# A change to a kernel

A Trainium2 kernel in Tile. Each change is traced through the code before it is run; then its result is given, and at the end why.

## The inputs

From the reference program:

~~~python
D_MODEL = 2048
BATCH = 1
SEQ = 256
DEPTH = 2
C_A = 512
H_B = 16
HEAD_DIM = 64
C_B = H_B * HEAD_DIM
C_C = 512
POOL_WINDOWS = (2, 4, 8, 16)
N_POOL_GROUPS = len(POOL_WINDOWS)
C_G = C_C // N_POOL_GROUPS
MIX_WIDTH = C_A + C_B + C_C
IN_WIDTH = 2 * C_A + 3 * C_B + C_C
CONV_WIDTH = 31
CONV_HALF = CONV_WIDTH // 2
DILATED_PATTERNS = ((128, 1), (512, 4), (2048, 16))
ATTN_BLOCK = 64
ROT_DIM = HEAD_DIM // 4
ROPE_THETA = 500000.0
FFN_HIDDEN = int(math.ceil((8 * D_MODEL / 3) / 256) * 256)
EPS = 1e-6
NEG = -1e30
kernel_name = "hybrid_conv_dilatedattn_pool_encoder"
_drawn_inputs = setup_inputs
def setup_inputs(seed: int = 0) -> dict:
    key = jax.random.key(seed)
    ks = jax.random.split(key, 20)
    f32 = jnp.float32
    def nrm(k, shape, scale):
        return jax.random.normal(k, shape, f32) * scale
    def gain(k, shape):
        return 1.0 + 0.05 * jax.random.normal(k, shape, f32)
    return {
        "x": jax.random.normal(ks[0], (BATCH, SEQ, D_MODEL), f32),
        "w_in": nrm(ks[1], (DEPTH, D_MODEL, IN_WIDTH), D_MODEL ** -0.5),
        "conv_w": nrm(ks[2], (DEPTH, CONV_WIDTH, C_A), CONV_WIDTH ** -0.5),
        "conv_b": nrm(ks[3], (DEPTH, C_A), 0.02),
        "conv_ln_g": gain(ks[4], (DEPTH, C_A)),
        "conv_ln_b": nrm(ks[5], (DEPTH, C_A), 0.02),
        "pool_w": nrm(ks[6], (DEPTH, N_POOL_GROUPS, C_G, C_G), C_G ** -0.5),
        "pool_scale": gain(ks[7], (DEPTH, C_C)),
        "g_mix": gain(ks[8], (DEPTH, MIX_WIDTH)),
        "w_out": nrm(ks[9], (DEPTH, MIX_WIDTH, D_MODEL), MIX_WIDTH ** -0.5),
        "g_pre_mix": gain(ks[10], (DEPTH, D_MODEL)),
        "g_post_mix": gain(ks[11], (DEPTH, D_MODEL)),
        "g_pre_ffn": gain(ks[12], (DEPTH, D_MODEL)),
        "g_post_ffn": gain(ks[13], (DEPTH, D_MODEL)),
        "w_gate": nrm(ks[14], (DEPTH, D_MODEL, FFN_HIDDEN), D_MODEL ** -0.5),
        "w_up": nrm(ks[15], (DEPTH, D_MODEL, FFN_HIDDEN), D_MODEL ** -0.5),
        "w_down": nrm(ks[16], (DEPTH, FFN_HIDDEN, D_MODEL), FFN_HIDDEN ** -0.5),
    }
def setup_inputs(seed=0):
    import zlib
    import numpy as np
    out = dict(_drawn_inputs(seed))
    spreads = {}
    factors = {'conv_ln_b': 4.083}
    for name, (base, spread) in spreads.items():
        noise = np.random.default_rng([zlib.crc32(name.encode()), seed]).standard_normal(out[name].shape)
        drawn = base * np.exp(spread * noise) if base else spread * noise
        out[name] = __import__('jax').numpy.asarray(drawn.astype(out[name].dtype))
    for name, factor in factors.items():
        out[name] = (out[name] * factor).astype(out[name].dtype)
    return out
~~~

## The kernel

This version passes the check below.

~~~python
from contextlib import ExitStack
import concourse.bass as bass
import concourse.tile as tile
from concourse import mybir
from concourse._compat import with_exitstack
F32 = mybir.dt.float32
F32R = mybir.dt.float32r
AF = mybir.ActivationFunctionType
ALU = mybir.AluOpType
AX = mybir.AxisListType
P = 128
S = 256
NT = S // P
D = 2048
KD = D // P
DEPTH = 2
C_A = 512
C_B = 1024
HALF_B = C_B // 2
HD = 64
ROT = 16
NHH = HALF_B // HD
FFN = 5632
CW = 31
CPAD = CW // 2
EPS = 1e-6
NB = 512
WIN_POOL = (2, 4, 8, 16)
LAG = 4
AHEAD = 3
RING = 8
RAW = 5
WARM = 3
@with_exitstack
def hybrid_encoder_kernel(
    ctx: ExitStack,
    tc: tile.TileContext,
    x, w_in, conv_w, conv_b, conv_ln_g, conv_ln_b, pool_w, pool_scale, g_mix,
    w_out, g_pre_mix, g_post_mix, g_pre_ffn, g_post_ffn, w_gate, w_up, w_down,
    c_ident, c_mask, c_rope, c_pool, out,
):
    nc = tc.nc
    ctx.enter_context(tc.manual_schedule())
    cst = ctx.enter_context(tc.tile_pool(name="cst", bufs=1))
    xp = ctx.enter_context(tc.tile_pool(name="xp", bufs=1))
    s4 = ctx.enter_context(tc.tile_pool(name="s4", bufs=22))
    s2 = ctx.enter_context(tc.tile_pool(name="s2", bufs=4))
    sm = ctx.enter_context(tc.tile_pool(name="sm", bufs=4))
    rawp = ctx.enter_context(tc.tile_pool(name="rawp", bufs=RAW))
    hlp = ctx.enter_context(tc.tile_pool(name="hlp", bufs=RING))
    acc0 = ctx.enter_context(tc.tile_pool(name="acc0", bufs=2, space=bass.MemoryType.PSUM))
    acc1 = ctx.enter_context(tc.tile_pool(name="acc1", bufs=2, space=bass.MemoryType.PSUM))
    trp = ctx.enter_context(tc.tile_pool(name="trp", bufs=2, space=bass.MemoryType.PSUM))
    scp = ctx.enter_context(tc.tile_pool(name="scp", bufs=1, space=bass.MemoryType.PSUM))
    pop = ctx.enter_context(tc.tile_pool(name="pop", bufs=1, space=bass.MemoryType.PSUM))
    accp = (acc0, acc1)
    class Job:
        def __init__(self, w, c0, kts, stat, done):
            self.w, self.c0, self.kts, self.stat, self.done = w, c0, kts, stat, done
            self.ps = [None, None]
    groups = []
    segments = []
    def add_jobs(jobs):
        for job in jobs:
            n = len(job.kts)
            for i in range(0, n, 2):
                groups.append((job, i))
    raw_t = {}
    hl_t = {}
    ptr = {"dma": 0, "prep": 0}
    def emit_dma(g):
        job, i = groups[g]
        k0 = job.kts[i][0]
        assert job.kts[i + 1][0] == k0 + 1
        t = rawp.tile([P, 2, NB], F32, tag="raw", name="raw")
        nc.sync.dma_start(
            t,
            job.w[k0 * P : (k0 + 2) * P, job.c0 : job.c0 + NB].rearrange(
                "(k p) n -> p k n", p=P
            ),
        )
        raw_t[g] = t
    def emit_prep(g):
        raw = raw_t.pop(g)
        hl = hlp.tile([P, 2, 2, NB], F32R, tag="hl", name="hl")
        if g == 0:
            nc.vector.tensor_copy(hl[:, 0], raw)
        else:
            nc.scalar.activation(hl[:, 0], raw, AF.Copy)
        nc.vector.tensor_tensor(hl[:, 1], raw, hl[:, 0].bitcast(F32), ALU.subtract)
        hl_t[g] = hl
    def pump(limit, tail):
        while ptr["prep"] < min(limit, len(groups)) and ptr["prep"] < tail + RING:
            while ptr["dma"] < min(ptr["prep"] + RAW, len(groups)):
                emit_dma(ptr["dma"])
                ptr["dma"] += 1
            emit_prep(ptr["prep"])
            ptr["prep"] += 1
    def emit_mm(g, t):
        job, i = groups[g]
        n = len(job.kts)
        if i == 0:
            job.ps[t] = accp[t].tile([P, NB], F32, tag=f"acc{t}", name=f"acc{t}")
        ps = job.ps[t]
        hl = hl_t[g]
        for j in range(2):
            xh, xl = job.stat(t, job.kts[i + j][1])
            first = i + j == 0
            last = i + j == n - 1
            nc.tensor.matmul(ps, xh, hl[:, 0, j], start=first, stop=False)
            nc.tensor.matmul(ps, xh, hl[:, 1, j], start=False, stop=False)
            nc.tensor.matmul(ps, xl, hl[:, 0, j], start=False, stop=last)
        if t == 1:
            hl_t.pop(g)
        if i + 2 >= n:
            job.ps[t] = None
            job.done(t, ps)
    tasks = []
    clock = {"step": 0}
    def spawn(gen, delay=0):
        tasks.append([clock["step"] + delay, gen])
    def run_tasks():
        i = 0
        while i < len(tasks):
            due, gen = tasks[i]
            if due <= clock["step"]:
                try:
                    w = next(gen)
                    tasks[i][0] = clock["step"] + (w or 1)
                except StopIteration:
                    tasks.pop(i)
                    continue
            i += 1
        clock["step"] += 1
    def rsqrt_mean(ss, n, cols, name):
        tot = ss
        if cols > 1:
            tot = sm.tile([P, 1], F32, tag="tot", name="tot")
            nc.vector.tensor_reduce(tot, ss, AX.X, ALU.add)
        ms = sm.tile([P, 1], F32, tag="ms", name="ms")
        nc.gpsimd.tensor_scalar(ms, tot, 1.0 / n, EPS, ALU.mult, ALU.add)
        rs = sm.tile([P, 1], F32, tag=name, name=name)
        nc.gpsimd.tensor_tensor(rs, ms, half_neg, ALU.pow)
        return rs
    def sumsq(dst, src):
        junk = s2.tile([P, NB], mybir.dt.bfloat16, tag="junk", name="junk", bufs=1)
        nc.scalar.activation(junk, src, AF.Square, accum_out=dst)
    def transpose4(srcs, dst, gcol):
        pst = trp.tile([P, 4, P], F32, tag="tr", name="tr")
        for j in range(4):
            nc.tensor.transpose(pst[:, j], srcs[j], ident)
        if gcol is None:
            nc.scalar.activation(dst[:, 0], pst, AF.Copy)
            nc.vector.tensor_tensor(dst[:, 1], pst, dst[:, 0].bitcast(F32), ALU.subtract)
        else:
            for j in range(4):
                g = gT[:, gcol + j : gcol + j + 1]
                nc.scalar.activation(dst[:, 0, j], pst[:, j], AF.Copy, scale=g)
            for j in range(4):
                g = gT[:, gcol + j : gcol + j + 1]
                nc.vector.scalar_tensor_tensor(
                    dst[:, 1, j], pst[:, j], g, dst[:, 0, j].bitcast(F32),
                    ALU.mult, ALU.subtract,
                )
    def blocks4(ap):
        return [ap[:, j * P : (j + 1) * P] for j in range(4)]
    def hl_tile(name):
        return s4.tile([P, 2, 4, P], F32R, tag="s4", name=name)
    def buf4(name, shape=(P, NT, NB)):
        return s4.tile(list(shape), F32, tag="s4", name=name)
    xT = {}
    yT = {}
    fT = {}
    rs_in = {}
    def stat_of(store):
        def stat(t, k):
            tl = store[t, k // 4]
            return tl[:, 0, k % 4], tl[:, 1, k % 4]
        return stat
    def xT_first(t, b):
        d = hl_tile("xT")
        transpose4(blocks4(xt[t, b]), d, 4 * b)
        xT[t, b] = d
    outs = {}
    oss = {}
    gpost = {}
    gpre = {}
    xg = {}
    def load_gain(src, l, dst):
        for h in range(2):
            g = s4.tile([P, 2, NB], F32, tag="s4", name="gain")
            nc.sync.dma_start(
                g, src[l, h * 1024 : (h + 1) * 1024].rearrange("(a n) -> a n", a=2)
                .partition_broadcast(P)
            )
            dst[h] = g
    def out_chunk_final(t, n):
        o = outs[n][:, t]
        if n == 0:
            oss[t] = sm.tile([P, 4], F32, tag=f"oss{t}", name="oss")
        sumsq(oss[t][:, n : n + 1], o)
        if n < 3:
            gain_chunk(t, n)
    def gain_chunk(t, n, eng=nc.gpsimd):
        o = outs[n][:, t]
        eng.tensor_tensor(o, o, gpost[n // 2][:, n % 2], ALU.mult)
    rs_post = {}
    def residual_scale(t):
        rs_post[t] = rsqrt_mean(oss[t], D, 4, f"rsp{t}")
    def x_update(t, n):
        nc.vector.scalar_tensor_tensor(
            xt[t, n], outs[n][:, t], rs_post[t], xt[t, n], ALU.mult, ALU.add
        )
    def x_gain(t, n, eng):
        g = s2.tile([P, NB], F32, tag="s2", name="xg")
        eng.tensor_tensor(g, xt[t, n], gpre[n // 2][:, n % 2], ALU.mult)
        xg[t, n] = g
    def x_store(t, n):
        nc.sync.dma_start(
            out[0, t * P : (t + 1) * P, n * NB : (n + 1) * NB], xt[t, n]
        )
    def xT_next(t, n):
        d = hl_tile("xT")
        transpose4(blocks4(xg.pop((t, n))), d, None)
        xT[t, n] = d
    ssx = {}
    def pre_sumsq(t, ns):
        if 0 in ns:
            ssx[t] = sm.tile([P, 4], F32, tag="ssx", name="ssx")
        for n in ns:
            sumsq(ssx[t][:, n : n + 1], xt[t, n])
    def pre_scale(t):
        ss = ssx[t]
        rs_in[t] = rsqrt_mean(ss, D, 4, f"rsin{t}")
    def mixer_jobs(l):
        st = {}
        bc = {}
        def load_layer():
            lnp = s4.tile([P, 2, NB], F32, tag="s4", name="lnp")
            nc.sync.dma_start(lnp[:, 0], conv_ln_g[l].partition_broadcast(P))
            nc.sync.dma_start(lnp[:, 1], conv_ln_b[l].partition_broadcast(P))
            pq = s4.tile([P, 2, NB], F32, tag="s4", name="pq")
            psc = pq[:, 0]
            nc.sync.dma_start(psc, pool_scale[l].partition_broadcast(P))
            pw = pq[:, 1].rearrange("p (g d) -> p g d", g=4)
            nc.sync.dma_start(pw, pool_w[l].rearrange("g c d -> c g d"))
            pm = []
            for t in range(NT):
                m = s4.tile([P, 4, S], F32, tag="s4", name="pm")
                nc.sync.dma_start(m, c_pool[:, t * P : (t + 1) * P].rearrange("g p s -> p g s"))
                pm.append(m)
            bc.update(lnp=lnp, psc=psc, pw=pw, pm=pm)
        def gate_done(t, ps):
            if t == 0:
                st["sig"] = buf4("sig")
            nc.scalar.activation(st["sig"][:, t], ps, AF.Sigmoid, scale=rs_in[t])
        def a_done(t, ps):
            if t == 0:
                st["h"] = buf4("h")
                st["hT"] = buf4("hT", (P, 4, S))
            nc.vector.scalar_tensor_tensor(
                st["h"][:, t], ps, rs_in[t], st["sig"][:, t], ALU.mult, ALU.mult
            )
            spawn(a_transpose(t), 2)
        def a_transpose(t):
            pst = trp.tile([P, 4, P], F32, tag="tr", name="tr")
            for j in range(4):
                nc.tensor.transpose(pst[:, j], st["h"][:, t, j * P : (j + 1) * P], ident)
            nc.scalar.activation(
                st["hT"][:, :, t * P : (t + 1) * P], pst, AF.Copy
            )
            if t == NT - 1:
                spawn(conv_task(), 1)
            return
            yield
        def conv_task():
            acc = buf4("cacc", (P, 4, S))
            n = 0
            for k in [CPAD] + [k for k in range(CW) if k != CPAD]:
                lo, hi = max(0, CPAD - k), min(S, S + CPAD - k)
                for c in range(4):
                    w = cwT[:, c, l * CW + k : l * CW + k + 1]
                    src = st["hT"][:, c, lo + k - CPAD : hi + k - CPAD]
                    if k == CPAD:
                        b = gT[:, G_CB + l * 4 + c : G_CB + l * 4 + c + 1]
                        nc.vector.tensor_scalar(acc[:, c], src, w, b, ALU.mult, ALU.add)
                    else:
                        nc.vector.scalar_tensor_tensor(
                            acc[:, c, lo:hi], src, w, acc[:, c, lo:hi], ALU.mult, ALU.add
                        )
                    n += 1
                    if n % 7 in (0, 3):
                        yield
            yA = buf4("yA")
            st["yA"] = yA
            for t in range(NT):
                yield 2
                pst = trp.tile([P, 4, P], F32, tag="tr", name="tr")
                for c in range(4):
                    nc.tensor.transpose(pst[:, c], acc[:, c, t * P : (t + 1) * P], ident)
                yield
                bs = sm.tile([P, 6], F32, tag="bs", name="bs")
                nc.vector.bn_stats(bs, pst.rearrange("p a b -> p (a b)"))
                mv = sm.tile([P, 2], F32, tag="mv", name="mv")
                nc.vector.bn_aggr(mv, bs)
                ve = sm.tile([P, 1], F32, tag="ve", name="ve")
                nc.gpsimd.tensor_scalar(ve, mv[:, 1:2], EPS, None, ALU.add)
                rstd = sm.tile([P, 1], F32, tag="rstd", name="rstd")
                nc.gpsimd.tensor_tensor(rstd, ve, half_neg, ALU.pow)
                yield
                y = yA[:, t]
                nc.vector.tensor_scalar(
                    y, pst.rearrange("p a b -> p (a b)"), mv[:, 0:1], rstd,
                    ALU.subtract, ALU.mult,
                )
                nc.gpsimd.tensor_tensor(y, y, bc["lnp"][:, 0], ALU.mult)
                nc.gpsimd.tensor_tensor(y, y, bc["lnp"][:, 1], ALU.add)
            yield 1
            for t in range(NT):
                nc.scalar.activation(yA[:, t], yA[:, t], AF.Silu)
            for t in range(NT):
                y = yA[:, t]
                ss = sm.tile([P, 1], F32, tag="ssA", name="ssA")
                sumsq(ss, y)
                rs = rsqrt_mean(ss, C_A, 1, "rsA")
                yield
                nc.scalar.activation(y, y, AF.Copy, scale=rs)
                yield
                d = hl_tile("yTA")
                transpose4(blocks4(y), d, G_MX + l * KD)
                yT[t, 0] = d
        def pool_done(t, ps):
            if t == 0:
                st["u"] = buf4("u")
            nc.scalar.activation(st["u"][:, t], ps, AF.Copy, scale=rs_in[t])
            if t == NT - 1:
                spawn(pool_task(), 2)
        def pool_task():
            pT = buf4("pT", (P, 4, S))
            for hf in range(2):
                pst = trp.tile([P, 2, S], F32, tag="tr", name="tr")
                for gi in range(2):
                    g = 2 * hf + gi
                    for t in range(NT):
                        nc.tensor.matmul(
                            pst[:, gi], st["u"][:, t, g * P : (g + 1) * P],
                            bc["pm"][t][:, g], start=t == 0, stop=t == NT - 1,
                        )
                nc.scalar.activation(pT[:, 2 * hf : 2 * hf + 2], pst, AF.Copy)
                yield
            yC = buf4("yC")
            yield
            for t in range(NT):
                pst = trp.tile([P, 4, P], F32, tag="tr", name="tr")
                for g in range(4):
                    nc.tensor.matmul(
                        pst[:, g], pT[:, g, t * P : (t + 1) * P], bc["pw"][:, g],
                        start=True, stop=True,
                    )
                y = yC[:, t]
                nc.vector.tensor_tensor(
                    y, pst.rearrange("p a b -> p (a b)"), bc["psc"], ALU.mult
                )
                ss = sm.tile([P, 1], F32, tag="ssC", name="ssC")
                sumsq(ss, y)
                rs = rsqrt_mean(ss, C_A, 1, "rsC")
                yield 2
                nc.scalar.activation(y, y, AF.Copy, scale=rs)
                yield
                d = hl_tile("yTC")
                transpose4(blocks4(y), d, G_MX + l * KD + 12)
                yT[t, 3] = d
        ysq = {}
        def qk_done(which, hf):
            def done(t, ps):
                if t == 0:
                    st[which, hf] = buf4(which)
                    st[which + "T", hf] = [
                        s4.tile([P, 4, S], F32R, tag="s4", name=which + "T") for _ in range(2)
                    ]
                z = st[which, hf][:, t]
                nc.scalar.activation(z, ps, AF.Copy, scale=rs_in[t])
                zr = z.rearrange("p (h e) -> p h e", e=HD)[:, :, :ROT]
                tab = sm.tile([P, 2, NHH, ROT], F32, tag="rtmp", name="rtmp", bufs=1)
                for c in range(2):
                    cb = rope[:, t, c].unsqueeze(1).to_broadcast([P, NHH, ROT])
                    nc.gpsimd.tensor_tensor(tab[:, c], zr, cb, ALU.mult)
                hr = ROT // 2
                nc.gpsimd.tensor_tensor(
                    zr[:, :, :hr], tab[:, 0, :, :hr], tab[:, 1, :, hr:], ALU.subtract
                )
                nc.gpsimd.tensor_tensor(
                    zr[:, :, hr:], tab[:, 0, :, hr:], tab[:, 1, :, :hr], ALU.add
                )
                spawn(qk_transpose(which, hf, t), 3)
            return done
        def qk_transpose(which, hf, t):
            pst = trp.tile([P, 4, P], F32, tag="tr", name="tr")
            for j in range(4):
                nc.tensor.transpose(
                    pst[:, j], st[which, hf][:, t, j * P : (j + 1) * P], ident
                )
            hi, lo = (a[:, :, t * P : (t + 1) * P] for a in st[which + "T", hf])
            nc.scalar.activation(hi, pst, AF.Copy)
            nc.vector.tensor_tensor(lo, pst, hi.bitcast(F32), ALU.subtract)
            return
            yield
        def v_done(hf):
            def done(t, ps):
                if t == 0:
                    st["v", hf] = buf4("v")
                nc.scalar.activation(st["v", hf][:, t], ps, AF.Copy, scale=rs_in[t])
            return done
        def head_task(hf, h):
            qT, kT, v = st["qT", hf], st["kT", hf], st["v", hf]
            pr, r0 = h // 2, (h % 2) * HD
            if h == 0:
                st["yB", hf] = buf4("yB")
            if h % 4 == 0:
                st["den", hf, h // 4] = sm.tile([P, NT, 4], F32, tag="den", name="den")
            den = st["den", hf, h // 4]
            sc = scp.tile([P, NT, S], F32, tag="sc", name="sc")
            pt = s2.tile([P, NT, S], F32, tag="s2", name="pt")
            mx = sm.tile([P, NT], F32, tag="mx", name="mx")
            for t in range(NT):
                for i, (a, b) in enumerate(((0, 0), (0, 1), (1, 0))):
                    nc.tensor.matmul(
                        sc[:, t], qT[a][r0 : r0 + HD, pr, t * P : (t + 1) * P],
                        kT[b][r0 : r0 + HD, pr], start=i == 0, stop=i == 2,
                    )
            for t in range(NT):
                nc.vector.tensor_tensor_reduce(
                    pt[:, t], sc[:, t], mask[:, t], 1.0, -3.0e38, ALU.add, ALU.max,
                    accum_out=mx[:, t : t + 1],
                )
            nmx = sm.tile([P, NT], F32, tag="nmx", name="nmx")
            nc.gpsimd.tensor_scalar(nmx, mx, -(HD ** -0.5), None, ALU.mult)
            yield
            for t in range(NT):
                nc.scalar.activation(
                    pt[:, t], pt[:, t], AF.Exp, bias=nmx[:, t : t + 1], scale=HD ** -0.5,
                    accum_out=den[:, t, h % 4 : h % 4 + 1],
                )
            yield
            pst = trp.tile([P, NT, S], F32, tag="tr", name="tr")
            for kt in range(NT):
                for t in range(NT):
                    nc.tensor.transpose(
                        pst[:, kt, t * P : (t + 1) * P], pt[:, t, kt * P : (kt + 1) * P], ident
                    )
            pT = s2.tile([P, NT, S], F32, tag="s2", name="pT")
            nc.scalar.activation(pT, pst, AF.Copy)
            yield 2
            if h % 4 == 0:
                st["po", hf] = pop.tile([P, NT, 4, HD], F32, tag="po", name="po")
            po = st["po", hf]
            for t in range(NT):
                for kt in range(NT):
                    nc.tensor.matmul(
                        po[:, t, h % 4], pT[:, kt, t * P : (t + 1) * P],
                        v[:, kt, h * HD : (h + 1) * HD], start=kt == 0, stop=kt == NT - 1,
                    )
            if h % 4 == 3:
                q4 = h // 4
                rden = sm.tile([P, NT, 4], F32, tag="rden", name="rden")
                nc.vector.reciprocal(rden, den)
                for t in range(NT):
                    nc.vector.tensor_tensor(
                        st["yB", hf][:, t, q4 * 256 : (q4 + 1) * 256].rearrange(
                            "p (h e) -> p h e", e=HD
                        ),
                        po[:, t],
                        rden[:, t].unsqueeze(2).to_broadcast([P, 4, HD]),
                        ALU.mult,
                    )
                if q4 == 1:
                    spawn(yB_task(hf), 2)
        def yB_task(hf):
            for t in range(NT):
                if hf == 0:
                    ysq[t] = sm.tile([P, 2], F32, tag=f"ysq{t}", name="ysq")
                y = st["yB", hf][:, t]
                sumsq(ysq[t][:, hf : hf + 1], y)
                d = hl_tile("yTB")
                transpose4(blocks4(y), d, G_MX + l * KD + 4 + 4 * hf)
                yT[t, 1 + hf] = d
                if hf == 1:
                    rs_b[t] = rsqrt_mean(ysq[t], C_B, 2, f"rsB{t}")
                yield
        rs_b = {}
        def attn_task(hf, pace):
            for h in range(NHH):
                spawn(head_task(hf, h))
                yield pace[h % len(pace)]
        def v_last(hf, pace):
            base = v_done(hf)
            def done(t, ps):
                base(t, ps)
                if t == NT - 1:
                    spawn(attn_task(hf, pace), 1)
            return done
        def k_last(hf, pace):
            base = qk_done("k", hf)
            def done(t, ps):
                base(t, ps)
                if t == NT - 1:
                    spawn(attn_task(hf, pace), 5)
            return done
        kin = [(k, k) for k in range(KD)]
        sx = stat_of(xT)
        q0, k0, v0, p0 = 1024, 2048, 3072, 4096
        wl = w_in[l]
        jobs = [
            Job(wl, C_A, kin, sx, gate_done),
            Job(wl, 0, kin, sx, a_done),
            Job(wl, p0, kin, sx, pool_done),
            Job(wl, q0, kin, sx, qk_done("q", 0)),
            Job(wl, k0, kin, sx, qk_done("k", 0)),
            Job(wl, v0, kin, sx, v_last(0, (2,))),
            Job(wl, q0 + HALF_B, kin, sx, qk_done("q", 1)),
            Job(wl, k0 + HALF_B, kin, sx, k_last(1, (1, 2))),
            Job(wl, v0 + HALF_B, kin, sx, v_done(1)),
        ]
        sy = stat_of(yT)
        def ac_done(n):
            def done(t, ps):
                if t == 0:
                    outs[n] = buf4("out")
                nc.scalar.activation(outs[n][:, t], ps, AF.Copy)
            return done
        def b_done(n):
            def done(t, ps):
                o = outs[n][:, t]
                nc.vector.scalar_tensor_tensor(o, ps, rs_b[t], o, ALU.mult, ALU.add)
                out_chunk_final(t, n)
            return done
        ac = [(k, k) for k in (12, 13, 14, 15, 0, 1, 2, 3)]
        bb = [(k, k) for k in range(4, 12)]
        for n in range(4):
            jobs.append(Job(w_out[l], n * NB, ac, sy, ac_done(n)))
        for n in range(4):
            jobs.append(Job(w_out[l], n * NB, bb, sy, b_done(n)))
        return jobs, load_layer
    def ffn_jobs(l):
        sx = stat_of(xT)
        kin = [(k, k) for k in range(KD)]
        sg = {}
        jobs = []
        parts = ((0, 1, 2, 3), (4, 5, 6, 7), (8, 9, 10))
        def gate_done(t, ps):
            sg[t] = s2.tile([P, NB], F32, tag="s2", name="sg")
            nc.scalar.activation(sg[t], ps, AF.Silu, scale=rs_in[t])
        def up_done(c):
            def done(t, ps):
                f = sg.pop(t)
                nc.vector.scalar_tensor_tensor(f, ps, rs_in[t], f, ALU.mult, ALU.mult)
                def tr():
                    d = hl_tile("fT")
                    transpose4(blocks4(f), d, None)
                    fT[t, c] = d
                    return
                    yield
                spawn(tr(), 1)
            return done
        def stat_f(c0):
            def stat(t, k):
                tl = fT[t, c0 + k // 4]
                return tl[:, 0, k % 4], tl[:, 1, k % 4]
            return stat
        def down_done(pi, n):
            def done(t, ps):
                if pi == 0 and t == 0:
                    outs[n] = buf4("out")
                o = outs[n][:, t]
                if pi == 0:
                    nc.scalar.activation(o, ps, AF.Copy)
                else:
                    nc.vector.tensor_tensor(o, ps, o, ALU.add)
                if pi == len(parts) - 1:
                    out_chunk_final(t, n)
            return done
        for pi, cs in enumerate(parts):
            for c in cs:
                jobs.append(Job(w_gate[l], c * NB, kin, sx, gate_done))
                jobs.append(Job(w_up[l], c * NB, kin, sx, up_done(c)))
            kts = [(cs[0] * 4 + k, k) for k in range(4 * len(cs))]
            for n in range(4):
                jobs.append(Job(w_down[l], n * NB, kts, stat_f(cs[0]), down_done(pi, n)))
        return jobs
    seg_info = []
    for l in range(DEPTH):
        jobs, load_layer = mixer_jobs(l)
        a = len(groups)
        add_jobs(jobs)
        seg_info.append(
            (a, len(groups), load_layer, (g_post_mix, l), (g_pre_ffn, l))
        )
        a = len(groups)
        add_jobs(ffn_jobs(l))
        nxt = (g_pre_mix, l + 1) if l + 1 < DEPTH else None
        seg_info.append((a, len(groups), None, (g_post_ffn, l), nxt))
    warm = s2.tile([P, NB], F32, tag="s2", name="warm")
    nc.vector.memset(warm, 0.0)
    tbl = cst.tile([P, 1], F32, name="tbl")
    nc.gpsimd.memset(tbl, 0.0)
    nc.scalar.activation(tbl, tbl, AF.Sigmoid)
    wps = scp.tile([P, NB], F32, tag="sc", name="wps")
    for i in range(WARM):
        nc.tensor.matmul(wps, warm[:, :P], warm, start=True, stop=True)
    half_neg = cst.tile([P, 1], F32, name="half_neg")
    nc.gpsimd.memset(half_neg, -0.5)
    xt = {}
    for t in range(NT):
        for n in range(4):
            xt[t, n] = xp.tile([P, NB], F32, tag=f"x{t}{n}", name=f"x{t}{n}")
    def load_x(t, n):
        nc.sync.dma_start(
            xt[t, n], x[0, t * P : (t + 1) * P, n * NB : (n + 1) * NB]
        )
    ident = cst.tile([P, P], F32, name="ident")
    g0row = s2.tile([P, P], F32, tag="s2", name="g0row")
    nc.sync.dma_start(ident, c_ident)
    nc.scalar.dma_start(g0row[:KD], g_pre_mix[0].rearrange("(k p) -> k p", p=P))
    for n in range(4):
        for t in range(NT):
            load_x(t, n)
            g = 2 * n + t
            if g < RAW:
                emit_dma(g)
    ptr["dma"] = RAW
    G_MX, G_CB, NG = KD, KD + DEPTH * KD, KD + DEPTH * KD + DEPTH * 4
    gT = cst.tile([P, NG], F32, name="gT")
    cwT = cst.tile([P, 4, DEPTH * CW], F32, name="cwT")
    mask = cst.tile([P, NT, S], F32, name="mask")
    rope = cst.tile([P, NT, 2, ROT], F32, name="rope")
    def setup_gains():
        pst = trp.tile([P, 4, P], F32, tag="tr", name="tr")
        nc.tensor.transpose(pst[:, 0, :KD], g0row[:KD], ident[:KD, :KD])
        nc.vector.tensor_copy(gT[:, :KD], pst[:, 0, :KD])
    rows = {}
    def load_setup():
        grow = s2.tile([P, P], F32, tag="s2", name="grow")
        cwrow = s2.tile([P, C_A], F32, tag="s2", name="cwrow")
        nc.sync.dma_start(grow[: DEPTH * KD], g_mix.rearrange("l (k p) -> (l k) p", p=P))
        nc.sync.dma_start(
            grow[DEPTH * KD : DEPTH * (KD + 4)], conv_b.rearrange("l (k p) -> (l k) p", p=P)
        )
        nc.sync.dma_start(cwrow[: DEPTH * CW], conv_w.rearrange("l k c -> (l k) c"))
        nc.sync.dma_start(rope, c_rope.rearrange("(t p) c r -> p t c r", p=P))
        nc.sync.dma_start(mask, c_mask.rearrange("(t p) k -> p t k", p=P))
        rows.update(grow=grow, cwrow=cwrow)
    def setup_rest():
        grow = rows["grow"]
        m = DEPTH * (KD + 4)
        pst = trp.tile([P, 4, P], F32, tag="tr", name="tr")
        nc.tensor.transpose(pst[:, 0, :m], grow[:m], ident[:m, :m])
        nc.vector.tensor_copy(gT[:, KD:NG], pst[:, 0, :m])
    def setup_conv():
        cwrow = rows["cwrow"]
        pst = trp.tile([P, 4, P], F32, tag="tr", name="tr")
        n = DEPTH * CW
        for c in range(4):
            nc.tensor.transpose(pst[:, c, :n], cwrow[:n, c * P : (c + 1) * P], ident[:n, :n])
        nc.vector.tensor_copy(cwT, pst[:, :, :n])
    setup_gains()
    for si, (g0, g1, load_layer, post, pre) in enumerate(seg_info):
        n = g1 - g0
        first_seg = si == 0
        last_seg = si == len(seg_info) - 1
        p1 = g0
        if first_seg:
            pump(g0 + 1, g0)
            xT_first(0, 0)
            xT_first(1, 0)
            pump(g0 + 2, g0)
        for s in range(n + LAG):
            t0 = g0 + s
            t1 = t0 - (1 if first_seg and s < 12 else LAG)
            if 7 <= s < n - 1:
                pump(t0 + 1 + AHEAD, p1)
            if s == n - 22:
                load_gain(*post, gpost)
                if pre is not None:
                    load_gain(*pre, gpre)
            if not last_seg and s == n + LAG - 1:
                xT_next(0, 0)
            if s < n:
                emit_mm(t0, 0)
            if s == n - 1:
                residual_scale(0)
            while p1 < g1 and p1 <= t1:
                emit_mm(p1, 1)
                p1 += 1
            if s == n - 1:
                if last_seg:
                    gain_chunk(0, 3, nc.vector)
                    for c in range(4):
                        x_update(0, c)
                        x_store(0, c)
                else:
                    gain_chunk(0, 3)
                    x_update(0, 0)
                    x_gain(0, 0, nc.vector)
                    x_update(0, 1)
                    x_gain(0, 1, nc.gpsimd)
                    x_update(0, 2)
                    x_gain(0, 2, nc.gpsimd)
                    pump(g1 + AHEAD, p1)
            if s == n + LAG - 1:
                if last_seg:
                    gain_chunk(1, 3, nc.vector)
                    residual_scale(1)
                    o = outs[2][:, 1]
                    nc.scalar.activation(o, o, AF.Copy, scale=rs_post[1])
                    nc.gpsimd.tensor_tensor(xt[1, 2], o, xt[1, 2], ALU.add)
                    for c in (0, 1, 3):
                        x_update(1, c)
                        x_store(1, c)
                    x_store(1, 2)
                else:
                    residual_scale(1)
                    x_update(0, 3)
                    gain_chunk(1, 3)
                    xT_next(0, 1)
            if first_seg:
                if s < 6:
                    xT_first(s % 2, s // 2 + 1)
                    pump(t0 + 3, p1)
                if s == 6:
                    pump(t0 + 4, p1)
                if s == 1:
                    load_setup()
                if s == 8:
                    setup_rest()
                if s == 10:
                    setup_conv()
                if s == 6:
                    pre_sumsq(0, range(4))
                    pre_scale(0)
                if s == 7:
                    pre_sumsq(1, range(4))
                    pre_scale(1)
            else:
                if s == 0:
                    x_update(1, 0)
                    x_gain(1, 0, nc.gpsimd)
                    x_gain(0, 3, nc.gpsimd)
                    pump(t0 + 4, p1)
                    xT_next(0, 2)
                if s == 1:
                    x_update(1, 1)
                    x_gain(1, 1, nc.gpsimd)
                    pump(t0 + 4, p1)
                if s == 2:
                    xT_next(1, 0)
                    x_update(1, 2)
                    x_gain(1, 2, nc.gpsimd)
                if s == 3:
                    xT_next(0, 3)
                    pump(t0 + 3, p1)
                    x_update(1, 3)
                    x_gain(1, 3, nc.gpsimd)
                if s in (4, 5, 6):
                    xT_next(1, s - 3)
                    pump(t0 + 3, p1)
                if s in (5, 6):
                    pre_sumsq(0, (2 * s - 10, 2 * s - 9))
                if s == 6:
                    pre_scale(0)
                if s in (8, 9):
                    pre_sumsq(1, (2 * s - 16, 2 * s - 15))
                if s == 9:
                    pre_scale(1)
            if load_layer is not None and s == 8:
                load_layer()
            run_tasks()
    assert not tasks
_INS = ["x", "w_in", "conv_w", "conv_b", "conv_ln_g", "conv_ln_b", "pool_w", "pool_scale",
        "g_mix", "w_out", "g_pre_mix", "g_post_mix", "g_pre_ffn", "g_post_ffn", "w_gate",
        "w_up", "w_down"]
_OUTS = [((1, 256, 2048), "float32")]
def _constants():
    import numpy as np
    ident = np.eye(P, dtype=np.float32)
    pos = np.arange(S)
    d = pos[None, :] - pos[:, None]
    cnt = (np.abs(d) <= 64).astype(np.int64) + (d % 4 == 0) + (d % 16 == 0)
    mask = np.where(cnt > 0, 8.0 * np.log(np.maximum(cnt, 1)), -1e30).astype(np.float32)
    half = ROT // 2
    inv = np.float32(500000.0) ** (-np.arange(0, ROT, 2, dtype=np.float32) / np.float32(ROT))
    ang = (pos.astype(np.float32)[:, None] * inv.astype(np.float32)[None, :]).astype(np.float32)
    rope = np.zeros((S, 2, ROT), np.float32)
    for i, f in enumerate((np.cos, np.sin)):
        rope[:, i, :half] = f(ang)
        rope[:, i, half:] = f(ang)
    pool = np.zeros((4, S, S), np.float32)
    for g, win in enumerate(WIN_POOL):
        for q in range(S):
            lo, hi = max(q - win // 2, 0), min(q + win - win // 2, S)
            pool[g, lo:hi, q] = 1.0 / (hi - lo)
            pool[g, q, q] -= 1.0
    return {"c_ident": ident, "c_mask": mask, "c_rope": rope, "c_pool": pool}
def kernel(**inputs):
    import numpy as _np
    import concourse.bacc as _bacc
    import concourse.tile as _tile
    from concourse import mybir as _mybir
    from concourse.bass_utils import run_bass_kernel_spmd as _run
    nc = _bacc.Bacc("TRN2", target_bir_lowering=False, num_devices=1)
    arrays, args = {}, []
    feeds = [(name, inputs[name]) for name in _INS] + list(_constants().items())
    for name, value in feeds:
        a = _np.ascontiguousarray(value)
        arrays[f"in_{name}_dram"] = a
        args.append(nc.dram_tensor(f"in_{name}_dram", a.shape, _mybir.dt.from_np(a.dtype), kind="ExternalInput").ap())
    for i, (shape, dtype) in enumerate(_OUTS):
        dt = _mybir.dt.from_np(_np.dtype(dtype))
        args.append(nc.dram_tensor(f"out_{i}_dram", shape, dt, kind="ExternalOutput").ap())
    with _tile.TileContext(nc) as tc:
        hybrid_encoder_kernel(tc, *args)
    r = _run(nc, [arrays], core_ids=[0])
    return r.results[0]["out_0_dram"]
~~~

## The check

Each version is built for the chip and then run in the instruction-level simulator with its race detector on. The run must end, and the outputs must be finite and agree with the reference within bounds. A version can fail by a data race, a semaphore race, a deadlock, NaN or inf, wrong values, a read of memory that it has not written, or a refusal by the build. The simulator fills memory that was never written with NaN and refuses most reads of bytes that still belong to an earlier tile. Tile gives a tile its slot at its first write; tiles of one tag take their slots in the order in which the code first writes them, while other ready work may be reordered; a deadlock over slots is found when the kernel is built. The race detector takes semaphore waits and drains, with what follows from them, as order. Queue order serves between TensorE's matmuls and transposes, except in the row-tile case below; on another engine it does not order a compute instruction's write after an earlier compute instruction's read, whatever the distance. It also counts as data races, when nothing orders them, two engines on one PSUM bank and 32-partition quadrant, reads included; two matmuls from different row tiles of one tiling mode into one bank and quadrant; and two Pool instructions in which different Q7 cores both read or both write the same 16 partitions, the cores being counted from each operand's start partition. A wait on an engine's compute instruction covers its earlier compute instructions. Most reads of SBUF or PSUM bytes last written under another tensor's name are refused, padding included.

## Change 1, to the kernel above

~~~diff
--- before.py
+++ after.py
@@ -29,7 +29,7 @@
 LAG = 4
 AHEAD = 3
 RING = 8
-RAW = 5
+RAW = 4
 WARM = 3
 @with_exitstack
 def hybrid_encoder_kernel(
@@ -44,8 +44,8 @@
     cst = ctx.enter_context(tc.tile_pool(name="cst", bufs=1))
     xp = ctx.enter_context(tc.tile_pool(name="xp", bufs=1))
     s4 = ctx.enter_context(tc.tile_pool(name="s4", bufs=22))
-    s2 = ctx.enter_context(tc.tile_pool(name="s2", bufs=4))
-    sm = ctx.enter_context(tc.tile_pool(name="sm", bufs=4))
+    s2 = ctx.enter_context(tc.tile_pool(name="s2", bufs=7))
+    sm = ctx.enter_context(tc.tile_pool(name="sm", bufs=3))
     rawp = ctx.enter_context(tc.tile_pool(name="rawp", bufs=RAW))
     hlp = ctx.enter_context(tc.tile_pool(name="hlp", bufs=RING))
     acc0 = ctx.enter_context(tc.tile_pool(name="acc0", bufs=2, space=bass.MemoryType.PSUM))
@@ -170,6 +170,7 @@
         return s4.tile(list(shape), F32, tag="s4", name=name)
     xT = {}
     yT = {}
+    yB = {}
     fT = {}
     rs_in = {}
     def stat_of(store):
@@ -236,6 +237,7 @@
         st = {}
         bc = {}
         def load_layer():
+            st["base"] = clock["step"] - 8
             lnp = s4.tile([P, 2, NB], F32, tag="s4", name="lnp")
             nc.sync.dma_start(lnp[:, 0], conv_ln_g[l].partition_broadcast(P))
             nc.sync.dma_start(lnp[:, 1], conv_ln_b[l].partition_broadcast(P))
@@ -367,10 +369,13 @@
                 yield 2
                 nc.scalar.activation(y, y, AF.Copy, scale=rs)
                 yield
+            while clock["step"] < st["base"] + 68:
+                yield
+            for t in range(NT):
                 d = hl_tile("yTC")
-                transpose4(blocks4(y), d, G_MX + l * KD + 12)
+                transpose4(blocks4(yC[:, t]), d, G_MX + l * KD + 12)
                 yT[t, 3] = d
-        ysq = {}
+                yield
         def qk_done(which, hf):
             def done(t, ps):
                 if t == 0:
@@ -408,20 +413,22 @@
         def v_done(hf):
             def done(t, ps):
                 if t == 0:
-                    st["v", hf] = buf4("v")
-                nc.scalar.activation(st["v", hf][:, t], ps, AF.Copy, scale=rs_in[t])
+                    st["v", hf] = [
+                        s4.tile([P, NT, NB], F32R, tag="s4", name="v") for _ in range(2)
+                    ]
+                hi, lo = (a[:, t] for a in st["v", hf])
+                nc.scalar.activation(hi, ps, AF.Copy, scale=rs_in[t])
+                nc.vector.scalar_tensor_tensor(
+                    lo, ps, rs_in[t], hi.bitcast(F32), ALU.mult, ALU.subtract
+                )
             return done
         def head_task(hf, h):
             qT, kT, v = st["qT", hf], st["kT", hf], st["v", hf]
             pr, r0 = h // 2, (h % 2) * HD
-            if h == 0:
-                st["yB", hf] = buf4("yB")
-            if h % 4 == 0:
-                st["den", hf, h // 4] = sm.tile([P, NT, 4], F32, tag="den", name="den")
-            den = st["den", hf, h // 4]
             sc = scp.tile([P, NT, S], F32, tag="sc", name="sc")
             pt = s2.tile([P, NT, S], F32, tag="s2", name="pt")
             mx = sm.tile([P, NT], F32, tag="mx", name="mx")
+            den = sm.tile([P, NT], F32, tag="den", name="den")
             for t in range(NT):
                 for i, (a, b) in enumerate(((0, 0), (0, 1), (1, 0))):
                     nc.tensor.matmul(
@@ -439,8 +446,14 @@
             for t in range(NT):
                 nc.scalar.activation(
                     pt[:, t], pt[:, t], AF.Exp, bias=nmx[:, t : t + 1], scale=HD ** -0.5,
-                    accum_out=den[:, t, h % 4 : h % 4 + 1],
-                )
+                    accum_out=den[:, t : t + 1],
+                )
+            yield
+            rden = sm.tile([P, NT], F32, tag="rden", name="rden")
+            nc.vector.reciprocal(rden, den)
+            nc.gpsimd.tensor_tensor(
+                pt, pt, rden.unsqueeze(2).to_broadcast([P, NT, S]), ALU.mult
+            )
             yield
             pst = trp.tile([P, NT, S], F32, tag="tr", name="tr")
             for kt in range(NT):
@@ -448,45 +461,60 @@
                     nc.tensor.transpose(
                         pst[:, kt, t * P : (t + 1) * P], pt[:, t, kt * P : (kt + 1) * P], ident
                     )
-            pT = s2.tile([P, NT, S], F32, tag="s2", name="pT")
-            nc.scalar.activation(pT, pst, AF.Copy)
+            pT = [s2.tile([P, NT, S], F32R, tag="s2", name="pT") for _ in range(2)]
+            nc.scalar.activation(pT[0], pst, AF.Copy)
+            nc.vector.tensor_tensor(pT[1], pst, pT[0].bitcast(F32), ALU.subtract)
             yield 2
-            if h % 4 == 0:
-                st["po", hf] = pop.tile([P, NT, 4, HD], F32, tag="po", name="po")
+            if h % 2 == 0:
+                st["po", hf] = pop.tile([P, 2, S], F32, tag="po", name="po")
             po = st["po", hf]
-            for t in range(NT):
-                for kt in range(NT):
+            n = 0
+            for kt in range(NT):
+                for a, b in ((0, 0), (0, 1), (1, 0)):
                     nc.tensor.matmul(
-                        po[:, t, h % 4], pT[:, kt, t * P : (t + 1) * P],
-                        v[:, kt, h * HD : (h + 1) * HD], start=kt == 0, stop=kt == NT - 1,
+                        po[:, h % 2], v[a][:, kt, pr * P : (pr + 1) * P], pT[b][:, kt],
+                        start=n == 0, stop=n == 5,
                     )
-            if h % 4 == 3:
-                q4 = h // 4
-                rden = sm.tile([P, NT, 4], F32, tag="rden", name="rden")
-                nc.vector.reciprocal(rden, den)
+                    n += 1
+            if h % 2 == 0:
+                return
+            if pr == 0:
+                yB[hf] = [s4.tile([P, 4, S], F32R, tag="s4", name="yB") for _ in range(2)]
+            hi, lo = yB[hf]
+            col = G_MX + l * KD + 4 + 4 * hf + pr
+            sq = sq_acc
+            if (hf, pr) != (0, 0):
+                sq = s2.tile([P, S], F32, tag="s2", name="sq")
+            rows = [slice(e * HD, (e + 1) * HD) for e in range(2)]
+            for e, r in enumerate(rows):
+                nc.scalar.activation(
+                    hi[r, pr], po[r, e], AF.Copy, scale=gT[r, col : col + 1]
+                )
+            for e, r in enumerate(rows):
+                nc.scalar.activation(sq[r], po[r, e], AF.Square)
+            for e, r in enumerate(rows):
+                nc.vector.scalar_tensor_tensor(
+                    lo[r, pr], po[r, e], gT[r, col : col + 1], hi[r, pr].bitcast(F32),
+                    ALU.mult, ALU.subtract,
+                )
+            if sq is not sq_acc:
+                nc.gpsimd.tensor_tensor(sq_acc, sq_acc, sq, ALU.add)
+            if hf == 1 and pr == 3:
+                yield 2
+                ssb = scp.tile([P, NT], F32, tag="sc", name="ssb")
                 for t in range(NT):
-                    nc.vector.tensor_tensor(
-                        st["yB", hf][:, t, q4 * 256 : (q4 + 1) * 256].rearrange(
-                            "p (h e) -> p h e", e=HD
-                        ),
-                        po[:, t],
-                        rden[:, t].unsqueeze(2).to_broadcast([P, 4, HD]),
-                        ALU.mult,
+                    nc.tensor.matmul(
+                        ssb[:, t : t + 1], sq_acc[:, t * P : (t + 1) * P], ones,
+                        start=True, stop=True,
                     )
-                if q4 == 1:
-                    spawn(yB_task(hf), 2)
-        def yB_task(hf):
-            for t in range(NT):
-                if hf == 0:
-                    ysq[t] = sm.tile([P, 2], F32, tag=f"ysq{t}", name="ysq")
-                y = st["yB", hf][:, t]
-                sumsq(ysq[t][:, hf : hf + 1], y)
-                d = hl_tile("yTB")
-                transpose4(blocks4(y), d, G_MX + l * KD + 4 + 4 * hf)
-                yT[t, 1 + hf] = d
-                if hf == 1:
-                    rs_b[t] = rsqrt_mean(ysq[t], C_B, 2, f"rsB{t}")
-                yield
+                ms = sm.tile([P, NT], F32, tag="msb", name="msb")
+                nc.vector.tensor_scalar(ms, ssb, 1.0 / C_B, EPS, ALU.mult, ALU.add)
+                rs = sm.tile([P, NT], F32, tag="rsb", name="rsb")
+                nc.gpsimd.tensor_tensor(
+                    rs, ms, half_neg.to_broadcast([P, NT]), ALU.pow
+                )
+                for t in range(NT):
+                    rs_b[t] = rs[:, t : t + 1]
         rs_b = {}
         def attn_task(hf, pace):
             for h in range(NHH):
@@ -516,12 +544,17 @@
             Job(wl, p0, kin, sx, pool_done),
             Job(wl, q0, kin, sx, qk_done("q", 0)),
             Job(wl, k0, kin, sx, qk_done("k", 0)),
-            Job(wl, v0, kin, sx, v_last(0, (2,))),
+            Job(wl, v0, kin, sx, v_last(0, (1, 2))),
             Job(wl, q0 + HALF_B, kin, sx, qk_done("q", 1)),
             Job(wl, k0 + HALF_B, kin, sx, k_last(1, (1, 2))),
             Job(wl, v0 + HALF_B, kin, sx, v_done(1)),
         ]
-        sy = stat_of(yT)
+        def sy(t, k):
+            if 4 <= k < 12:
+                hi, lo = (a[:, k % 4, t * P : (t + 1) * P] for a in yB[k // 4 - 1])
+                return hi, lo
+            tl = yT[t, k // 4]
+            return tl[:, 0, k % 4], tl[:, 1, k % 4]
         def ac_done(n):
             def done(t, ps):
                 if t == 0:
@@ -609,6 +642,9 @@
         nc.tensor.matmul(wps, warm[:, :P], warm, start=True, stop=True)
     half_neg = cst.tile([P, 1], F32, name="half_neg")
     nc.gpsimd.memset(half_neg, -0.5)
+    ones = cst.tile([P, 1], F32, name="ones")
+    nc.gpsimd.memset(ones, 1.0)
+    sq_acc = cst.tile([P, S], F32, name="sq_acc")
     xt = {}
     for t in range(NT):
         for n in range(4):
~~~

### Trace

**1. The diff, hunk by hunk.**
- `RAW` goes from 5 to 4, so the raw ring has 4 slots of 4 KiB.
- `s2` goes from 4 to 7 bufs and `sm` from 4 to 3. `s4` stays at `bufs=22`.
- `yB = {}` is added, and `st["base"]` is set in `load_layer`.
- In `pool_task` the `yTC` tiles (tag s4) move to a loop that waits for `base + 68`, which keeps `yC` live until then.
- `v` becomes two F32R s4 tiles.
- `head_task` gets a `den` per head, a Pool normalisation of `pt`, two `pT` tiles (tag s2), `po` as [P,2,S], and `yB[hf]` as two s4 tiles. `sq` and `ssb` (scp bank) are added, and `yB_task` goes.
- `v_last` paces (1, 2) instead of (2,), and `sy` reads `yB`.
- `ones` and `sq_acc` are added in cst.

**2. SBUF space, in bytes per partition.**
- s4 is 22·4096 = 90112, s2 is 7·2048 = 14336, and junk is 1024.
- hlp is 65536, raw is 16384, and xp is 16384.
- cst is 512+224+992+2048+256+1024+3·32 = 5152.
- sm has 23 small tags ·3·32 = 2208, plus rtmp 1024, which gives 3232.

The sum is 212160. The Trainium skill's SBUF page gives 224 − 16 KiB, about 208 KiB, so it fits with roughly 700 bytes left.

**3. Raw ring at 4.** `pump` runs `while ptr["dma"] < min(ptr["prep"] + RAW, ...)`. The DMA for group p+3 comes before prep p and reuses the slot of p−1, whose prep is already emitted. The start emits groups 0..3 and sets `ptr["dma"] = RAW`. The ring holds.

**4. s2 at 7.** With pace (1, 2), heads start at 0, 1, 3, 4, 6, 7. `pt` lives from +0 to +3 and two `pT` tiles from +3 to +5. At step 4: heads 0 and 1 hold four pT, heads 2 and 3 hold two pt, total 6. At step 6, head 1 finishes and needs `sq`: two pT plus two pt plus sq is 5. It never exceeds 7. For sm at 3, `mx` closes within one step, `nmx` and `den` in the next. That also holds.

**5. Are the new operands legal and the mathematics right?** `po[:, h % 2]` is v-pair columns (128) by queries (256), and rows `e*HD` of `po[r, e]` belong to head e. Both halves share one bank. Head 1's `start` clears bits after head 0's group is complete, and the PSUM page says bits are cleared, not data. `sq_acc` is written on rows 0–63 and 64–127 at (0,0) before any add. GpSimd touches only SBUF here (`pt`, `sq_acc`, `rs`). `rs_b` is set two steps after the last head, at step 89, and `b_done` first uses it at 91. No fault is found.

**6. `yTC` delay.** `st["base"]` is written at s = 8, long before the pool task. The loops run at 68 and 69, and the first reads `yT[0, 3]` and `yT[1, 3]` come at 72 and 76. The order is right.

**7. s4 slots: is a 23rd tile first written while 22 are live?** Steps count from the mixer segment's start, and each input job is 8 groups.
- Conv: `a_done(1)` runs at 19, the transposes at 21, and conv starts at 22. There are 17 yields for n%7 = 0 and 18 for n%7 = 3, so 35 in all, and the taps end at 57. `yield 2` gives conv's `pst` at 59, bn_stats at 60, and the first write of `yA` (`nc.vector.tensor_scalar(y, ...)`) at 61.
- Attention 0: `v_last` t = 1 is at 51, so heads start at 52, 53, 55, 56, 58, 59, 61, 62. Head 1 reaches its final section at 58 and first writes `yB[0]`, two tiles.
- q half 1: t = 0 is at 55 and t = 1 at 59. Its transposes are at 58 (first writes of the two qT tiles) and 62 (last read of `q`).

**8. The tally at step 61, before `yA`.**

| s4 tiles | count | last use |
|---|---|---|
| xT | 8 | v half 1, from 64 on |
| lnp | 1 | 65 |
| cacc | 1 | 63 |
| yC | 1 | 69 |
| qT, kT half 0 | 4 | head 7's scores, 62 |
| v half 0 (hi, lo) | 2 | 67 |
| q half 1 | 1 | 62 |
| qT half 1 | 2 | later heads |
| yB[0] | 2 | output jobs |

The total is 22. Already dead are sig (19), h (21), u and pm (30), pT and pq (35), q half 0 (38), k half 0 (46), and hT (57). `yA` is the 23rd.

The kernel before the change is counted the same way. It has two yTC in place of yC, one v and one yB, which gives 21, so `yA` was the 22nd. The bound was exactly met. The change takes away one tile (yTC to yC) and adds two.

**9. Can a later instruction free a slot without VectorE getting past the `yA` write?** The earliest frees are at 62: `q` by TensorE's transposes, and qT/kT half 0 by head 7's scores.
- The transposes need a `tr` slot, of which there are two. Conv's `pst` from 59 holds one, because the blocked `tensor_scalar` is its last reader.
- Head 4 (start 58) takes the other at 61, after conv in the task list. It releases it only after `nc.vector.tensor_tensor(pT[1], pst, ...)`, which stands behind the blocked write on VectorE.
- The `qk_transpose` at 62 therefore finds no `tr` slot.
- Head 7's scores need the single `sc` slot, which head 6's VectorE reduction at 61 must release. That too is behind the blocked write.
- `cacc` is freed by transposes at 63, which also need a `tr` slot.

Each way out waits on VectorE, and VectorE waits for the slot. The cycle closes if the code's order is kept on VectorE, as `tc.manual_schedule()` suggests. That function's own text is not printed. If other ready VectorE work may pass the blocked write, `q` would be released and the cycle would open.

**10. Remaining places.** `tr` between conv's `pst` and its last read: one other tile at 59, and one at 64 for the second `pst`, so this tag alone is sound. Half 1 heads start at 72, and `st["v", 1]` exists from 71. `yB[1]` pairs finish at 78, 81, 84 and 87, before groups 90 and 91 read them.

**11. Weighing.** Values, PSUM use and operand rules show no fault, and the space fits narrowly. The one fault is the s4 tag: 23 live tiles against `bufs=22` at the first write of `yA` in layer 0, with the releases behind that write. The forecast is a deadlock over slots, found at build. The remaining doubt is how far the scheduler may reorder VectorE.

Verdict before the run: it deadlocks (chance of passing: 17 in 100).

### Result

The version deadlocked.

~~~text
DeadlockException: Deadlock detected!
Tile yA_1648 (needed by I-1833, InstTensorScalarPtr from kernel.py::314) is waiting for a slot of tag 's4' of pool 's4' (bufs=22); all of that tag's slots are held by cacc_715, kT_1137, kT_1138, lnp_460, qT_1539, qT_1540, qT_913, qT_914, q_1538, v_1331, v_1332, xT_145, xT_159, xT_185, xT_217, xT_255, xT_286, xT_317, xT_348, yB_1684, yB_1685, yC_931.
Tile raw_1925 (needed by I-1926, InstDMACopy from kernel.py::76) is waiting for a slot of tag 'raw' (without tag= or offset=, a tile's tag is its name) of pool 'rawp' (bufs=4); all of that tag's slots are held by raw_1725, raw_1778, raw_1816, raw_1876.
Tile tr_1893 (needed by I-1894, InstMatmult from kernel.py::405) is waiting for a slot of tag 'tr' (without tag= or offset=, a tile's tag is its name) of pool 'trp' (bufs=2); all of that tag's slots are held by tr_1748, tr_1850.
If the tiles on a line above must be live at the same time, raise bufs= for their tag or give some of them another tag.
  line 855, in kernel: with _tile.TileContext(nc) as tc:
~~~

## Trying a fix

Steps 8 and 9 found this fault. `yA_1648` waits while the 22 printed holders fill `s4`; `tr_1893` waits on `tr_1748` and `tr_1850`. A repair must order `yA`'s first write after step 62's releases. Waiting before conv's transposes costs no space and leaves change 1 whole.

~~~diff
--- before.py
+++ after.py
@@ -296,4 +296,6 @@
             yA = buf4("yA")
             st["yA"] = yA
+            while clock["step"] < st["base"] + 59:
+                yield
             for t in range(NT):
                 yield 2
~~~

Conv's transposes move to 61 and `yA`'s first write to 63, after `q` and the four half 0 `qT`/`kT` tiles are last read at 62. Live `s4` tiles then peak at 22 before that and are 19 at 63 and 66. The `yTA` tiles move to 70 and 72, still before their reads at 74 and 78. Space is unchanged. The remaining risk is a value or race fault later in the new attention path, which the deadlock hid. Chance of passing: 85 in 100.

The patched version passed the check.

The run confirms that waiting until `base + 59` ends the slot deadlock and hides no second fault that the check sees; the patched version was not run on a chip. It cures the fault and keeps change 1 whole, giving up conv's earlier start on `yA`. "A repair must order" is too strong: by step 8's table a 23rd slot would also serve, once about 3,400 more bytes are freed, for instance at `RING`.

## Why change 1 failed

The rule that decides the case is the check's: a tile takes its slot at its first write, and one tag's tiles are first written in code order. Before the change `v` and `yB` were single tiles, and `yB[0]` was first written only at head 3's end, step 62, so `yA` found a free slot at step 61.

On a chip. The build stops while the instructions are being ordered, so no program exists and nothing reaches a chip.

The trace in hindsight. The forecast before the run was right, by the right cause; step 7, the table of step 8 and step 9 decided it.

Step 8 is false in "which gives 21, so `yA` was the 22nd": the old yB was first written at head 3's end (start 58, plus 4), step 62, so 20 tiles were live and `yA` was the 21st. The bound of 22 was met one step later, by `yB`. It is also false in "adds two": at step 61 the change adds three (one v, two yB).

Step 4 is false for half 0 in "head 1 finishes and needs `sq`": at `(hf, pr)` equal to (0, 0) `sq_acc` is used.

The result settles step 9's open doubt: no reordering of VectorE opened the cycle.

The patched version leaves no spare s4 slot from step 58 until the releases at 62, so one more tile first written there would have to wait, and would deadlock again if those releases stand behind its write.

To carry over. When a change adds tiles to a shared tag, or moves a first write or a last use, tally the tag's live tiles at each first write, counting each tile from first write to last use, read or write, and check whether the next release stands behind the blocked instruction.
